# A change to a kernel

A Trainium2 kernel in raw Bass. Each change is traced through the code before it is run; then its result is given, and at the end why.

## The inputs

From the reference program:

~~~python
D_MODEL = 1024
BATCH = 1
SEQ = 512
DEPTH = 2
CHUNK = 64
N_MIXERS = 4
GROUP_WIDTH = D_MODEL // N_MIXERS
MIX_WIDTH = N_MIXERS * GROUP_WIDTH
GM_HEADS = 4
GM_HEAD_DIM = GROUP_WIDTH // GM_HEADS
GM_BLOCK = 128
MLA_HEADS = 4
MLA_NOPE_DIM = 64
MLA_ROPE_DIM = 32
MLA_QK_DIM = MLA_NOPE_DIM + MLA_ROPE_DIM
MLA_V_DIM = GROUP_WIDTH // MLA_HEADS
MLA_Q_RANK = 192
MLA_KV_RANK = 128
ROPE_THETA = 10000.0
ATTN_BLOCK = 128
S5_GROUP = 16
S5_GROUPS = GROUP_WIDTH // S5_GROUP
S5_STATE = 64
S5_DT_MIN = 1e-3
S5_DT_MAX = 1e-1
HG_HEADS = 4
HG_DK = GROUP_WIDTH // HG_HEADS
HG_DV = GROUP_WIDTH // HG_HEADS
D_FF = 2816
CONV_W = 3
DN_ALPHA = (2 * DEPTH) ** 0.25
DN_BETA = (8 * DEPTH) ** -0.25
ADA_SCALE = 0.25
IN_SIZES = (GROUP_WIDTH, GROUP_WIDTH, MLA_Q_RANK, MLA_KV_RANK, MLA_ROPE_DIM,
            GROUP_WIDTH, GROUP_WIDTH, GROUP_WIDTH, GROUP_WIDTH, GROUP_WIDTH)
IN_COLS = sum(IN_SIZES)
IN_SPLITS = tuple(sum(IN_SIZES[:i + 1]) for i in range(len(IN_SIZES) - 1))
~~~

The reference program's inputs, by name, type and shape:

~~~text
x: float32 [1, 512, 1024]
c: float32 [1, 1024]
ln_in_g: float32 [1024]
ln_in_b: float32 [1024]
hg_lb_logits: float32 [2, 256]
w_ada: float32 [2, 1024, 6144]
b_ada: float32 [2, 6144]
w_in: float32 [2, 1024, 2144]
gm_ln_g: float32 [2, 256]
gm_ln_b: float32 [2, 256]
gm_ws: float32 [2, 4, 128, 128]
gm_bs: float32 [2, 4, 128]
mla_q_norm: float32 [2, 192]
mla_kv_norm: float32 [2, 128]
mla_w_uq: float32 [2, 192, 384]
mla_w_ukv: float32 [2, 128, 512]
s5_a_re: float32 [2, 16, 64]
s5_a_im: float32 [2, 16, 64]
s5_b_re: float32 [2, 16, 64, 16]
s5_b_im: float32 [2, 16, 64, 16]
s5_c_re: float32 [2, 16, 16, 64]
s5_c_im: float32 [2, 16, 16, 64]
s5_d: float32 [2, 256]
s5_log_step: float32 [2, 16]
s5_w_glu: float32 [2, 256, 256]
s5_b_glu: float32 [2, 256]
hg_norm_g: float32 [2, 256]
merge_g: float32 [2, 1024]
w_out: float32 [2, 1024, 1024]
ln1_g: float32 [2, 1024]
ln1_b: float32 [2, 1024]
w_up: float32 [2, 1024, 5632]
conv_w: float32 [2, 3, 5632]
conv_b: float32 [2, 5632]
w_down: float32 [2, 2816, 1024]
ln2_g: float32 [2, 1024]
ln2_b: float32 [2, 1024]
~~~

## The kernel

This version passes the check below. Parts that the changes do not touch are left out, as marked.

~~~python
from contextlib import ExitStack
import concourse.bass as bass
from concourse import mybir
F32 = mybir.dt.float32
F32R = mybir.dt.float32r
I32 = mybir.dt.int32
ALU = mybir.AluOpType
ACT = mybir.ActivationFunctionType
AX_X = mybir.AxisListType.X
P = 128
D = 1024
T = 512
L = 2
KD = D // P
NB = T // P
CHUNK = 64
NCH = T // CHUNK
GW = 256
CT = GW // P
QR = 192
QH = QR // 2
ROPE = 32
NOPE = 64
QK = NOPE + ROPE
HEADS = 4
HD = 64
ST = 8
DFF = 2816
KF = DFF // P
NP2 = KF // 2
ALPHA = (2 * L) ** 0.25
SCALE = float(QK) ** -0.5
LEVELS = [32, 16, 8, 4, 2, 1]
NEG = -1.0e30
MAGIC = 12582912.0
TWO_PI = 6.283185
(U0, U1, F0, F1, Q0, Q1, I0, I1, G0, G1, CKV, CQ0, CQ1, AV0, AV1, AU0, AU1) = range(17)
NPROJ = 17
ORDER = [("win", j) for j in range(NPROJ)] + [("out", m) for m in range(KD)] + \
    [("up", m) for m in range(2 * KF)] + [("down", k) for k in range(KF)]
POS = {c: n for n, c in enumerate(ORDER)}
RING = 4
AHEAD = RING - 1
SLOT = KD * P
NCHUNK = len(ORDER)
NVIRT = -(-NCHUNK // RING) * RING
SLOT_TOTAL = [len(range(s, NCHUNK, RING)) for s in range(RING)]
FIRST_OUT, FIRST_UP, FIRST_DOWN = POS[("out", 0)], POS[("up", 0)], POS[("down", 0)]
NSPLIT = NCHUNK - FIRST_OUT
SCRATCH = 24064
MOD_L = 48
MOD_PRE = MOD_BODY = L * MOD_L // (L + 1)
MOD_EARLY = 8
ARING = 2
assert MOD_PRE * (L + 1) == L * MOD_L and MOD_PRE % ARING == 0
DOWN_DONE = [KD - 1] + list(range(KD - 1))
def mods_after(j):
    if j < MOD_EARLY // 2:
        return range(2 * j, 2 * j + 2)
    if 6 <= j < 6 + ST:
        return range(MOD_EARLY + 3 * (j - 6), MOD_EARLY + 3 * (j - 5))
    return range(0)
PA = [("b_ada", 48), ("gm_g", GW), ("gm_b", GW), ("gm_ws", HEADS * P), ("gm_bs", CT * P),
      ("q_norm", 2), ("kv_norm", 1), ("w_uq", 2 * HEADS * QK), ("w_uqs", 2 * HEADS * ROPE), ("w_ukv", 2 * GW),
      ("s5_are", CT * 64), ("s5_aim", CT * 64), ("s5_ls", CT * 64), ("s5_bre", CT * 64), ("s5_bim", CT * 64),
      ("s5_cre", ST * 16), ("s5_cim", ST * 16), ("s5_sre", ST), ("s5_sim", ST), ("s5_sls", ST),
      ("s5_d", CT), ("w_glu", CT * GW), ("b_glu", CT), ("hg_lb", CT * L), ("hg_sel", CT * L), ("hg_g", CT),
      ("merge", KD), ("ln1_g", KD), ("ln1_b", KD)]
PB = [("conv_w", 3 * 2 * KF), ("conv_b", 2 * KF), ("ln2_g", KD), ("ln2_b", KD), ("ln2_a", 1)]
CF = [("rope_c", T), ("rope_s", T), ("iota", T), ("reset", T), ("ident", P), ("ones", P), ("head", 2), ("nhead", 2),
      ("pair", 2), ("half_pi", 1), ("mask_q", P), ("mask_k", P), ("levels", 7 * P), ("lng", KD), ("lnb", KD)]
def offsets(pack):
    at, o = {}, 0
    for name, n in pack:
        at[name] = (o, n)
        o += n
    return at, o
PA_AT, PA_N = offsets(PA)
PB_AT, PB_N = offsets(PB)
CF_AT, CF_N = offsets(CF)
def trunk(nc, x, consts, c_row, par_a, par_b, w_ada, w_in, w_out, w_up, w_down, out):
    ctx = ExitStack()
    with ctx:
        def sb(name, shape, dt=F32):
            return ctx.enter_context(nc.sbuf_tensor(name, shape, dt))
        banks = [ctx.enter_context(nc.psum_tensor(f"bank{i}", [P, T], F32)) for i in range(8)]
        def twins(name, shape):
            with nc.sbuf_tensor(name, shape, F32) as plain:
                pass
            return plain, sb(name + "_r", shape, F32R)
        xa = sb("xa", [P, KD, T])
        hm, hm_r = twins("hm", [P, KD, T])
        ym, ym_r = twins("ym", [P, KD, T])
        ring, ring_r = twins("ring", [P, RING, SLOT])
        ada = sb("ada", [P, ARING, D])
        silu_c = sb("silu_c", [P, D])
        mods = sb("mods", [P, L * MOD_L])
# ... lines 98 to 100 left out
        mod = sb("mod", [P, 40])
        s1c = sb("s1c", [P, KD])
        s2c = sb("s2c", [P, KD])
        g1p = sb("g1p", [P, KD])
        g2p = sb("g2p", [P, KD])
        ga = sb("ga", [P, 2, KD])
        st = sb("st", [P, 64])
        small = sb("small", [P, 96])
        scr, scr_r = twins("scr", [P, SCRATCH])
        idle = sb("idle", [P, 128])
        taken = [0]
        def carve(n, at=None):
            a = taken[0] if at is None else at
            if at is None:
                taken[0] += n
            assert a + n <= SCRATCH, a + n
            return scr[:, a:a + n]
        def tiles(ap, n, w=T):
            return ap.rearrange("p (n w) -> p n w", w=w)
# ... lines 120 to 158 left out
        hf = tiles(carve(KF * T, 0), KF)
        cv0 = wh0 + RING * SLOT
        cv = tiles(carve(6 * T, cv0), 6)
        hs0 = cv0 + 6 * T
        hs = tiles(scr_r[:, hs0:hs0 + 4 * T], 4)
        assert hs0 + 4 * T <= taken[0] - 2 * T and taken[0] == SCRATCH
        def sems(*names):
            return {n: ctx.enter_context(nc.semaphore(n)) for n in names}
        ada_in = [ctx.enter_context(nc.semaphore(f"ada_in{i}")) for i in range(ARING)]
        landed = [ctx.enter_context(nc.semaphore(f"landed{i}")) for i in range(RING)]
        S = {
            **sems("const_in", "para_in", "parb_in", "x_in", "chunk_used", "c_in", "layer_done", "mixers_done", "out_done"),
            **sems("dve_chain", "act_chain", "pool_chain"),
# ... lines 172 to 174 left out
            **sems("s5_ang", "s5_trig", "s5_par", "s5_turn", "s5_tab", "s5_b", "s5_pin", "s5_bp", "s5_pout", "s5_h", "s5_c",
                   "s5_y", "s5_gelu", "s5_glu", "s5_gate", "s5_done"),
# ... lines 177 to 185 left out
        def p_a(name, a=0, n=None):
            o, w = PA_AT[name]
            return pa[:, o + a:o + (w if n is None else a + n)]
        def p_b(name, a=0, n=None):
            o, w = PB_AT[name]
            return pb[:, o + a:o + (w if n is None else a + n)]
        def c_f(name, a=0, n=None):
            o, w = CF_AT[name]
            return cf[:, o + a:o + (w if n is None else a + n)]
        ident = c_f("ident")
        ones = c_f("ones")
# ... lines 197 to 200 left out
        def idle_col():
            carried[0] += 1
            return idle[:, carried[0] - 1:carried[0]]
        def wait_apart(eng, s, value):
            eng.wait_ge(s, value)
            carry[eng]()
        class Chain:
            def __init__(self, eng, s, per_layer):
                self.eng, self.s, self.per, self.l, self.n, self.base = eng, s, per_layer, 0, 0, 0
            def post(self, ins):
                self.n += 1
                ins.then_inc(self.s, 1)
                return ins
            def settle(self):
                self.eng.wait_ge(self.s, self.l * self.per + (self.base + self.n))
            def settle_apart(self):
                wait_apart(self.eng, self.s, self.l * self.per + (self.base + self.n))
            def link(self, ins):
                self.post(ins)
                self.settle()
            def layer(self, l):
                self.base, self.n, self.l = self.base + self.n, 0, l
            def close(self, ins):
                assert self.per > self.n, self.n
                ins.then_inc(self.s, self.per - self.n)
        @block.sync
        def _(sp):
            sp.dma_start(silu_c[:, :], c_row).then_inc(S["c_in"], 16)
            sp.dma_start(cf[:, :], consts).then_inc(S["const_in"], 16)
            sp.dma_start(xa[:, :, :], x).then_inc(S["x_in"], 16)
            for i in range(MOD_PRE):
                if i >= ARING:
                    sp.wait_ge(S["ada_used"], i - ARING + 1)
                sp.dma_start(ada[:, i % ARING, :], w_ada[0, i]).then_inc(ada_in[i % ARING], 16)
            with sp.Fori(0, L) as l:
                sp.wait_ge(S["mixers_done"], l + 1)
                sp.dma_start(pa[:, :], par_a[l]).then_inc(S["para_in"], 16)
                def load(n):
                    kind, j = ORDER[n]
                    sp.wait_ge(S["chunk_used"], l * NVIRT + (n + 1))
                    src = {"win": w_in, "out": w_out, "up": w_up, "down": w_down}[kind]
                    sp.dma_start(ring[:, n % RING, :], src[l, j]).then_inc(landed[n % RING], 16)
                for n in range(FIRST_UP):
                    load(n)
                    if n == 4:
                        sp.wait_ge(S["layer_done"], l + 1)
                        sp.dma_start(pb[:, :], par_b[l]).then_inc(S["parb_in"], 16)
                    for i in mods_after(n):
                        sp.wait_ge(S["ada_used"], l * MOD_BODY + (MOD_PRE + i - ARING + 1))
                        sp.dma_start(ada[:, i % ARING, :], w_ada[l + 1, i]).then_inc(ada_in[i % ARING], 16)
                used0 = sp.snap(l * NVIRT + (FIRST_UP + 1))
                with sp.Fori(0, NP2) as i:
                    used = sp.snap(used0 + i * 4)
                    need = [used] + [sp.snap(used + r) for r in range(1, 4)]
                    for r in range(4):
                        n = FIRST_UP + r
                        sp.wait_ge(S["chunk_used"], need[r])
                        sp.dma_start(ring[:, n % RING, :], w_up[l, i * 4 + r]).then_inc(landed[n % RING], 16)
                for n in range(FIRST_DOWN, NCHUNK):
                    load(n)
            sp.wait_ge(S["ln_x"], (2 * L + 1) * KD)
            sp.dma_start(out, xa[:, :, :]).then_inc(S["out_done"], 16)
            sp.wait_ge(S["out_done"], 16)
        @block.tensor
        def _(pe):
            mm = nc.tensor.matmul
            carry[pe] = lambda: mm(banks[7][:, 63:64], ones, ones[:, 0:1], start=True, stop=True)
            def chunk(l, n):
                need = l * (16 * SLOT_TOTAL[n % RING]) + 16 * (n // RING + 1)
                pe.wait_ge(landed[n % RING], need)
                return ring[:, n % RING, :].rearrange("p (k m) -> p k m", m=P)
            def parts(n):
                return [a[:, n % RING, :].rearrange("p (k m) -> p k m", m=P) for a in (wh, ring_r)]
            def thrice(dst, w_hi, w_lo, x_hi, x_lo, start, stop):
                first = mm(dst, w_hi, x_hi, start=start, stop=False)
                mm(dst, w_lo, x_hi, start=False, stop=False)
                return first, mm(dst, w_hi, x_lo, start=False, stop=stop)
            def row_stats(src, nk, rows, col, rhs):
                w = rhs.shape[-1]
                for b in range(NB):
                    for k in range(nk):
                        last = mm(banks[7][:, col + w * b:col + w * (b + 1)], src[0:rows, k, b * P:(b + 1) * P],
                                  rhs, start=(k == 0), stop=(k == nk - 1))
                return last
            def norm_stats(before, n, k):
                pe.wait_ge(S["ln_sq"], before * KD + (n + 1))
                for src, col in ((xa, 64), (hm, 68)):
                    for b in range(NB):
                        last = mm(banks[7][:, col + b:col + b + 1], src[:, k, b * P:(b + 1) * P], ones[:, 0:1],
                                  start=(n == 0 and col + b == 64), stop=(n == KD - 1), skip_group_check=True)
                if n == KD - 1:
                    last.then_inc(S["ln_stat"], 1)
            def norm_spread(n):
                pe.wait_ge(S["ln_diag"], n)
                for r in range(2):
                    last = mm(banks[r][:, :], ones, dg[:, r, :], start=True, stop=True)
                last.then_inc(S["ln_bcast"], 1)
# ... lines 298 to 302 left out
            with pe.Fori(0, L) as l:
                for k in range(KD):
                    pe.wait_ge(S["h_ready"], (2 * l) * KD + (k + 1))
                def s5_b(t):
                    if t == 0:
                        pe.wait_ge(S["s5_par"], 1 + l)
                        pe.wait_ge(S["proj_out"], l * NPROJ + U1 + 1)
                    else:
                        pe.wait_ge(S["s5_pin"], l * ST + t)
                    c, q = t // 4, t % 4
                    rows = slice(32 * q, 32 * q + 32)
                    for r in range(2):
                        last = mm(banks[2 + r][:, :], bd[rows, r, c, :], ym[rows, 4 + c, :], start=True, stop=True,
                                  tile_position=(32 * q, 0))
                    last.then_inc(S["s5_b"], 1)
                def s5_c(t):
                    pe.wait_ge(S["s5_h"], l * ST + (t + 1))
                    c, q = t // 4, t % 4
                    rows = slice(32 * q, 32 * q + 32)
                    for r in range(2):
                        last = mm(banks[4 + c][rows, :], cbd[:, r, t, :], hh[:, r, :], start=(r == 0), stop=(r == 1))
                    last.then_inc(S["s5_c"], 1)
# ... lines 325 to 458 left out
                def scores(i):
                    h, b = i // NB, i % NB
                    if i == 0:
                        pe.wait_ge(S["q_out"], l * HEADS + HEADS)
                        pe.wait_ge(S["v_out"], l * NB + NB)
                        pe.wait_ge(S["k_out"], l * HEADS + HEADS)
                    if i >= 2:
                        pe.wait_ge(S["sc_exp"], l * 16 + i - 1)
                    mm(banks[i % 2][:, 0:(b + 1) * P], qh[0:QK, h, b * P:(b + 1) * P], kt[0:QK, h, 0:(b + 1) * P],
                       start=True, stop=False, skip_group_check=True)
                    mm(banks[i % 2][:, b * P:(b + 1) * P], c_f("mask_q")[0:1, :], c_f("mask_k")[0:1, :], start=False,
                       stop=True, skip_group_check=True).then_inc(S["sc_mm"], 1)
                def turn(i):
                    b = i % NB
                    pe.wait_ge(S["sc_norm"], l * 16 + i + 1)
                    if i >= 2:
                        pe.wait_ge(S["pt_out"], l * 16 + i - 1)
                    for k in range(b + 1):
                        last = nc.tensor.transpose(banks[2 + i % 2][:, k * P:(k + 1) * P], pp[:, i % 2, k * P:(k + 1) * P],
                                                   ident)
                    last.then_inc(S["pt_mm"], 1)
                def values(i):
                    h, b = i // NB, i % NB
                    pe.wait_ge(S["pt_out"], l * 16 + i + 1)
                    for k in range(b + 1):
                        last = mm(banks[4 + h // 2][64 * (h % 2):64 * (h % 2) + 64, b * P:(b + 1) * P],
                                  vb[:, k, h * HD:(h + 1) * HD], ptt[:, i % 2, k * P:(k + 1) * P],
                                  start=(k == 0), stop=(k == b))
                    last.then_inc(S["pv_mm"], 1)
# ... lines 488 to 529 left out
                with pe.Fori(0, NP2) as i:
                    for r in range(4):
# ... lines 532 to 539 left out
                        last.then_inc(S["up_mm"], 1)
                def down(k, slot, half, f_need, w_need):
                    pe.wait_ge(S["f_lo"], f_need)
                    pe.wait_ge(S["w_lo"], w_need)
# ... lines 544 to 561 left out
                pe.wait_ge(S["ln_sq"], (2 * l + 2) * KD + 1)
                mm(banks[7][:, 63:64], ones, ones[:, 0:1], start=True, stop=True).then_inc(S["chunk_used"], NVIRT - NCHUNK)
                for n, k in enumerate(DOWN_DONE):
                    norm_stats(2 * l + 2, n, k)
                norm_spread(2 * l + 3)
        @block.vector
        def _(v):
            V = nc.vector
            carry[v] = lambda: V.memset(idle_col(), 0.0)
            ch = Chain(v, S["dve_chain"], 1024)
            def norm(n):
# ... lines 573 to 589 left out
                    ch.post(V.tensor_tensor(xa[:, k, :], xa[:, k, :], banks[0][:, :], ALU.mult))
                ch.settle()
                for k in range(KD):
                    V.tensor_tensor(xa[:, k, :], xa[:, k, :], banks[1][:, :], ALU.subtract).then_inc(S["ln_normed"], 1)
            def modulation(f, dst):
                slot = f % ARING
                v.wait_ge(ada_in[slot], 16 * (f // ARING + 1))
                V.scalar_tensor_tensor(ada[:, slot, :], ada[:, slot, :], 1.0, silu_c[:, :], ALU.mult, ALU.mult,
                                       accum_out=dst).then_inc(S["ada_used"], 1)
            def modulation_body(l, i):
                slot = i % ARING
                v.wait_ge(ada_in[slot], l * (16 * MOD_BODY // ARING) + 16 * ((MOD_PRE + i) // ARING + 1))
                V.scalar_tensor_tensor(ada[:, slot, :], ada[:, slot, :], 1.0, silu_c[:, :], ALU.mult, ALU.mult,
                                       accum_out=mods[:, bass.ds(l * MOD_BODY + (MOD_PRE + i), 1)])\
                    .then_inc(S["ada_used"], 1)
            def rows_rstd(n_stat, n_sd, cols, width, inv_n, eps, dst):
                v.wait_ge(S["r_stat"], n_stat)
                V.tensor_scalar(st[:, dst:dst + width], banks[7][:, cols:cols + width], inv_n, eps, ALU.mult, ALU.add)\
                    .then_inc(S["r_var"], 1)
                v.wait_ge(S["r_sd"], n_sd)
                ch.link(V.reciprocal(st[:, dst:dst + width], st[:, dst:dst + width]))
            def diagonals(r, cols, last_inc):
                for b in range(NB):
                    ins = V.tensor_scalar(dg[:, r, b * P:(b + 1) * P], ident, st[:, cols[b]:cols[b] + 1], None, ALU.mult)
                if last_inc:
                    ins.then_inc(S["r_diag"], 1)
            v.wait_ge(S["const_in"], 16)
            V.tensor_scalar(ga[:, :, :], c_f("lng", 0, 2 * KD).rearrange("p (a b) -> p a b", a=2), ALPHA, None, ALU.mult)\
# ... lines 618 to 622 left out
            for i in range(2 * KD, MOD_PRE):
                modulation(i, mods[:, i:i + 1])
            V.memset(small[:, 88:89], 0.0).then_inc(S["up_conv"], 4)
            V.memset(small[:, 89:90], 0.0).then_inc(S["up_h"], 2)
            V.memset(small[:, 90:91], 0.0).then_inc(S["mixers_done"], 1)
            V.memset(small[:, 91:92], 0.0).then_inc(S["layer_done"], 1)
            with v.Fori(0, L) as l:
                ch.layer(l)
                v.wait_ge(S["ln_x"], (2 * l + 1) * KD)
                v.wait_ge(S["para_in"], 16 * l + 16)
                W = lambda i: sp_[:, i * P:(i + 1) * P]
                are, aim = p_a("s5_are"), p_a("s5_aim")
                v.wait_ge(S["s5_ang"], 3 * l + 1)
                ch.post(V.tensor_tensor(W(1), W(0), are, ALU.mult))
                ch.post(V.tensor_tensor(W(2), W(0), aim, ALU.mult))
# ... lines 638 to 644 left out
                ch.link(V.scalar_tensor_tensor(W(3), W(3), MAGIC, W(2), ALU.subtract, ALU.subtract))
                V.scalar_tensor_tensor(W(4), W(3), -1.0, W(3), ALU.mult, ALU.max).then_inc(S["s5_ang"], 1)
                v.wait_ge(S["s5_trig"], l + 1)
                ch.post(V.tensor_tensor(W(6), W(5), W(6), ALU.mult))
# ... lines 649 to 687 left out
                lb, omlb = small[:, 40:42], small[:, 42:44]
                ch.post(V.tensor_tensor(small[:, 44:46], lg[:, :, 0], lg[:, :, 1], ALU.max))
                ch.settle()
                for j in range(L):
                    ins = V.tensor_tensor(small[:, 46 + 2 * j:48 + 2 * j], lg[:, :, j], small[:, 44:46], ALU.subtract)
                ins.then_inc(S["s5_par"], 1)
                v.wait_ge(S["s5_ang"], 3 * l + 3)
                ch.link(V.tensor_tensor(small[:, 50:52], small[:, 46:48], small[:, 48:50], ALU.add))
                ch.link(V.reciprocal(small[:, 50:52], small[:, 50:52]))
                ch.link(V.tensor_tensor(small[:, 52:54], small[:, 48:50], small[:, 50:52], ALU.mult))
                sel = p_a("hg_sel").rearrange("p (c j) -> p c j", j=L)
                ch.link(V.tensor_tensor(lb, small[:, 52:54], sel[:, :, 1], ALU.mult))
                ch.link(V.tensor_scalar(omlb, lb, -1.0, 1.0, ALU.mult, ALU.add))
                v.wait_ge(S["ada_used"], l * MOD_BODY + MOD_PRE)
                ch.post(V.tensor_tensor(mod[:, 0:16], mods[:, bass.ds(l * MOD_L, 16)], p_a("b_ada", 0, 16), ALU.add))
                ch.settle()
                V.tensor_scalar(s1c[:, :], mod[:, 8:16], 1.0, 1.0 / ALPHA, ALU.add, ALU.mult).then_inc(S["mod_ready"], 1)
                def s5_in(t):
                    v.wait_ge(S["s5_b"], l * ST + t + 1)
                    v.wait_ge(S["s5_tab"], l * ST + t + 1)
                    if t:
                        v.wait_ge(S["s5_bp"], l * ST + t)
                    ch.post(V.tensor_tensor(pin[:, 0, :], banks[2][:, :], cos_t[:, t, :], ALU.mult))
                    ch.post(V.tensor_tensor(pin[:, 1, :], banks[3][:, :], sin_t[:, t, :], ALU.mult))
                    ch.post(V.tensor_tensor(pin[:, 2, :], banks[3][:, :], cos_t[:, t, :], ALU.mult))
                    ch.settle()
                    V.tensor_tensor(pin[:, 3, :], banks[2][:, :], sin_t[:, t, :], ALU.mult).then_inc(S["s5_pin"], 1)
# ... lines 715 to 727 left out
                def s5_skip(c):
                    v.wait_ge(S["s5_c"], l * ST + 4 * c + 4)
                    V.scalar_tensor_tensor(ym[:, 4 + c, :], ym[:, 4 + c, :], p_a("s5_d", c, 1), banks[4 + c][:, :],
                                           ALU.mult, ALU.add).then_inc(S["s5_y"], 1)
# ... lines 732 to 737 left out
                            modulation_body(l, MOD_EARLY + 3 * t + i)
                    if t:
                        s5_out(t - 1)
                s5_skip(0)
                s5_skip(1)
                v.wait_ge(S["ada_used"], l * MOD_BODY + (MOD_PRE + MOD_BODY))
                ch.post(V.tensor_tensor(mod[:, 16:40], mods[:, bass.ds(l * MOD_L + 16, 24)], p_a("b_ada", 16, 24), ALU.add))
                ch.post(V.tensor_tensor(g2p[:, :], mods[:, bass.ds(l * MOD_L + 40, 8)], p_a("b_ada", 40, 8), ALU.add))
                ch.settle()
                ch.post(V.tensor_scalar(g2p[:, :], g2p[:, :], 1.0, None, ALU.add))
                ch.post(V.tensor_scalar(g1p[:, :], mod[:, 16:24], 1.0, None, ALU.add))
                V.tensor_scalar(s2c[:, :], mod[:, 32:40], 1.0, 1.0 / ALPHA, ALU.add, ALU.mult).then_inc(S["mod_ready"], 1)
                V.tensor_scalar(ga[:, :, :], p_a("ln1_g", 0, 2 * KD).rearrange("p (a b) -> p a b", a=2), ALPHA, None,
                                ALU.mult).then_inc(S["ln_par"], 1)
                v.wait_ge(S["proj_out"], l * NPROJ + F1 + 1)
                for c in range(CT):
                    ch.post(V.tensor_scalar(bc[:, c, :], sg[:, c, :], omlb[:, c:c + 1], lb[:, c:c + 1], ALU.mult, ALU.add))
                ch.settle()
                for c in range(CT):
                    ch.post(V.tensor_scalar(kc[:, c, :], bc[:, c, :], -1.0, 1.0, ALU.mult, ALU.add))
                ch.settle()
# ... lines 759 to 763 left out
                    ch.post(V.tensor_tensor_scan(bc[:, c, :], c_f("reset"), sg[:, c, :], 0.0, ALU.mult, ALU.add))
# ... lines 765 to 864 left out
                ch.post(V.tensor_tensor(kk, kk, c_f("rope_c")[NOPE:QK, :], ALU.mult))
                ch.post(V.tensor_tensor(ks, ks, c_f("rope_s")[NOPE:QK, :], ALU.mult))
# ... lines 867 to 871 left out
                    ch.post(V.tensor_tensor(qh[0:QK, h, :], banks[2 * (h % 2)][0:QK, :], c_f("rope_c")[0:QK, :], ALU.mult))
# ... lines 873 to 877 left out
                def softmax_max(i):
                    b = i % NB
                    v.wait_ge(S["sc_mm"], l * 16 + i + 1)
                    ch.link(V.tensor_reduce(st[:, 48 + i % 2:49 + i % 2], banks[i % 2][:, 0:(b + 1) * P], AX_X, ALU.max))
                    if i >= 2:
                        v.wait_ge(S["sc_exp"], l * 16 + i - 1)
                    V.tensor_scalar(st[:, 50 + i % 2:51 + i % 2], st[:, 48 + i % 2:49 + i % 2], -SCALE, None, ALU.mult).then_inc(S["sc_max"], 1)
                def softmax_norm(i):
                    b = i % NB
                    v.wait_ge(S["sc_exp"], l * 16 + i + 1)
                    ch.link(V.reciprocal(st[:, 54 + i % 2:55 + i % 2], st[:, 52 + i % 2:53 + i % 2]))
                    V.tensor_scalar(pp[:, i % 2, 0:(b + 1) * P], pp[:, i % 2, 0:(b + 1) * P], st[:, 54 + i % 2:55 + i % 2],
                                    None, ALU.mult).then_inc(S["sc_norm"], 1)
# ... lines 891 to 913 left out
                    ch.post(V.tensor_tensor(avt[:, b, :], avt[:, b, :], p_a("gm_g"), ALU.mult))
                ch.settle()
                for b in range(NB):
                    ins = V.tensor_tensor(avt[:, b, :], avt[:, b, :], p_a("gm_b"), ALU.add)
# ... lines 918 to 922 left out
                        ch.post(V.tensor_tensor(kc[:, c, cols], banks[2 + c][:, cols], p_a("gm_bs", c * P, P), ALU.add))
# ... lines 924 to 977 left out
                def inner_low(half, tile, need):
                    v.wait_ge(S["f_hi"], need)
                    V.tensor_tensor(hs[:, 2 + half, :], tile, hs[:, half, :].bitcast(F32), ALU.subtract).then_inc(S["f_lo"], 1)
# ... lines 981 to 990 left out
                norm(2 * l + 3)
                V.memset(small[:, 94:95], 0.0).then_inc(S["layer_done"], 1)
                ch.close(V.memset(idle_col(), 0.0))
        @block.scalar
        def _(a):
            A = nc.scalar.activation
            carry[a] = lambda: A(idle_col(), c_f("half_pi"), ACT.Identity)
            ch = Chain(a, S["act_chain"], 256)
            def norm_square(before, n, k):
                if before is not None:
                    a.wait_ge(S["resid"], before + (n + 1))
                A(hm[:, k, :], xa[:, k, :], ACT.Square).then_inc(S["ln_sq"], 1)
            def norm(n):
                a.wait_ge(S["ln_var"], n)
                A(st[:, 8:12], st[:, 8:12], ACT.Sqrt).then_inc(S["ln_sd"], 1)
                a.wait_ge(S["ln_par"], n)
                for k in range(KD):
                    a.wait_ge(S["ln_normed"], (n - 1) * KD + (k + 1))
                    A(xa[:, k, :], xa[:, k, :], ACT.Identity, scale=ga[:, 0, k:k + 1], bias=ga[:, 1, k:k + 1])\
                        .then_inc(S["ln_x"], 1)
            a.wait_ge(S["const_in"], 16)
            a.wait_ge(S["c_in"], 16)
            A(silu_c[:, :], silu_c[:, :], ACT.Silu).then_inc(S["silu_ready"], 1)
            a.wait_ge(S["x_in"], 16)
            for k in range(KD):
                norm_square(None, k, k)
            norm(1)
            def weights_high(l, q):
                n = FIRST_OUT + q
                a.wait_ge(landed[n % RING], l * (16 * SLOT_TOTAL[n % RING]) + 16 * (n // RING + 1))
                A(wh[:, n % RING, :], ring[:, n % RING, :], ACT.Identity).then_inc(S["w_hi"], 1)
            with a.Fori(0, L) as l:
                ch.layer(l)
                W = lambda i: sp_[:, i * P:(i + 1) * P]
                a.wait_ge(S["para_in"], 16 * l + 16)
                A(W(0), p_a("s5_ls"), ACT.Exp)
                A(small[:, 24:32], p_a("s5_sls"), ACT.Exp).then_inc(S["s5_ang"], 1)
                a.wait_ge(S["s5_ang"], 3 * l + 2)
                A(W(5), W(1), ACT.Exp)
                A(small[:, 32:40], small[:, 0:8], ACT.Exp)
                A(W(6), W(4), ACT.Sin, scale=-TWO_PI, bias=c_f("half_pi"))
                A(W(7), W(3), ACT.Sin, scale=-TWO_PI).then_inc(S["s5_trig"], 1)
                for t in range(ST):
                    a.wait_ge(S["s5_turn"], l * ST + t + 1)
                    ch.link(A(cos_t[:, t, :], sin_t[:, t, :], ACT.Abs))
                    A(sin_t[:, t, :], sin_t[:, t, :], ACT.Sin, scale=-TWO_PI)
                    A(cos_t[:, t, :], cos_t[:, t, :], ACT.Sin, scale=-TWO_PI, bias=c_f("half_pi")).then_inc(S["s5_tab"], 1)
                a.wait_ge(S["s5_par"], l + 1)
                A(small[:, 46:50], small[:, 46:50], ACT.Exp).then_inc(S["s5_ang"], 1)
                for j in range(NPROJ):
                    a.wait_ge(S["proj_mm"], l * NPROJ + j + 1)
                    bank = banks[j % 2]
                    tok = bank[:, :].rearrange("p (b n) -> p b n", n=P)
                    if j in (U0, U1):
                        A(ym[:, 4 + j - U0, :], bank[:, :], ACT.Identity).then_inc(S["proj_out"], 1)
                    elif j in (F0, F1):
                        A(sg[:, j - F0, :], bank[:, :], ACT.Sigmoid).then_inc(S["proj_out"], 1)
# ... lines 1048 to 1051 left out
                    elif j in (G0, G1):
                        A(ym[:, 6 + j - G0, :], bank[:, :], ACT.Sigmoid).then_inc(S["proj_out"], 1)
                    elif j == CKV:
                        A(ckv[:, 0, :], bank[:, :], ACT.Identity).then_inc(S["proj_out"], 1)
# ... lines 1056 to 1060 left out
                    else:
                        A(ym[:, j - AU0, :], bank[:, :], ACT.Gelu_apprx_tanh).then_inc(S["proj_out"], 1)
                for c in range(CT):
                    a.wait_ge(S["s5_y"], l * CT + c + 1)
                    A(ym[:, 4 + c, :], ym[:, 4 + c, :], ACT.Gelu_apprx_tanh).then_inc(S["s5_gelu"], 1)
                a.wait_ge(S["s5_glu"], l + 1)
                A(pout[:, 0, :], banks[0][:, :], ACT.Sigmoid, bias=p_a("b_glu", 0, 1))
# ... lines 1068 to 1074 left out
                A(qe[:, 0, :], bc[:, 0, :], ACT.Exp)
                A(qe[:, 1, :], bc[:, 1, :], ACT.Exp).then_inc(S["hg_exp"], 1)
                a.wait_ge(S["hg_ktr"], l + 1)
                A(ketok[:, 0, :], banks[2][:, :], ACT.Identity)
                A(ketok[:, 1, :], banks[3][:, :], ACT.Identity).then_inc(S["hg_ktok"], 1)
                for s in range(2 * len(LEVELS)):
                    a.wait_ge(S["hg_larg"], l * 12 + s + 1)
                    A(ee[:, s % 2, :], ee[:, s % 2, :], ACT.Exp).then_inc(S["hg_lexp"], 1)
                a.wait_ge(S["hg_omm"], l + 1)
                A(ke[:, 0, :], banks[4][:, :], ACT.Square)
# ... lines 1085 to 1093 left out
                for h in range(HEADS):
                    a.wait_ge(S["k_mm"], l * HEADS + h + 1)
                    A(kt[0:NOPE, h, :], banks[4 + h % 2][0:NOPE, :], ACT.Identity).then_inc(S["k_out"], 1)
                for b in range(NB):
                    a.wait_ge(S["v_mm"], l * NB + b + 1)
                    A(vb[:, b, :], (banks[6] if b % 2 == 0 else banks[4])[:, 0:GW], ACT.Identity).then_inc(S["v_out"], 1)
                def soft_exp(i):
                    b = i % NB
                    a.wait_ge(S["sc_max"], l * 16 + i + 1)
                    if i >= 2:
                        a.wait_ge(S["pt_mm"], l * 16 + i - 1)
                        a.wait_ge(S["sc_norm"], l * 16 + i - 1)
                    A(pp[:, i % 2, 0:(b + 1) * P], banks[i % 2][:, 0:(b + 1) * P], ACT.Exp, scale=SCALE,
                      bias=st[:, 50 + i % 2:51 + i % 2], accum_out=st[:, 52 + i % 2:53 + i % 2]).then_inc(S["sc_exp"], 1)
                def turned(i):
                    b = i % NB
                    a.wait_ge(S["pt_mm"], l * 16 + i + 1)
                    if i >= 2:
                        a.wait_ge(S["pv_mm"], l * 16 + i - 1)
                    A(ptt[:, i % 2, 0:(b + 1) * P], banks[2 + i % 2][:, 0:(b + 1) * P], ACT.Identity).then_inc(S["pt_out"], 1)
# ... lines 1114 to 1135 left out
                for k in range(KD):
                    a.wait_ge(S["y_out"], l * KD + (k + 1))
                    A(yh[:, k, :], ym[:, k, :], ACT.Identity).then_inc(S["y_hi"], 1)
                for m in range(KD):
                    weights_high(l, AHEAD + m)
# ... lines 1141 to 1143 left out
                with a.Fori(0, NP2) as i:
                    for r in range(4):
# ... lines 1146 to 1148 left out
                        A(cv[:, r, :], banks[2 + r][:, :], ACT.Identity, scale=pb[:, bass.ds(m * 3 + (o + 2), 1)],
                          bias=pb[:, bass.ds(m + ob, 1)]).then_inc(S["up_tap"], 1)
                        if r % 2:
                            a.wait_ge(S["up_conv"], l * (2 * KF) + i * 4 + r + 1 + 4)
# ... lines 1153 to 1156 left out
                def inner_high(half, tile, need):
                    if need is not None:
                        wait_apart(a, S["down_mm"], need)
                    A(hs[:, half, :], tile, ACT.Identity).then_inc(S["f_hi"], 1)
# ... lines 1161 to 1181 left out
        def _(g):
            G = nc.gpsimd
            carry[g] = lambda: G.tensor_tensor(idle_col(), c_f("half_pi"), c_f("half_pi"), ALU.add)
            g.wait_ge(S["const_in"], 16)
            ch = Chain(g, S["pool_chain"], 64)
            def modulate(l, which, scale, shift):
                for k in range(KD):
                    if k == 0:
                        g.wait_ge(S["mod_ready"], 2 * l + (which + 1))
                    wait_apart(g, S["ln_x"], (2 * l + which) * KD + (k + 1))
                    G.tensor_scalar(hm[:, k, :], xa[:, k, :], scale[:, k:k + 1], shift[:, k:k + 1], ALU.mult, ALU.add)\
                        .then_inc(S["h_ready"], 1)
            with g.Fori(0, L) as l:
                ch.layer(l)
                wait_apart(g, S["s5_ang"], 3 * l + 2)
                for t in range(ST):
                    ch.post(G.tensor_scalar(cos_t[:, t, :], c_f("iota"), small[:, 8 + t:9 + t], 0.0, ALU.mult, ALU.add))
                    ch.settle_apart()
                    ch.post(G.tensor_scalar(sin_t[:, t, :], cos_t[:, t, :], 1.0, MAGIC, ALU.mult, ALU.add))
                    ch.settle_apart()
                    ch.link(G.tensor_scalar(sin_t[:, t, :], sin_t[:, t, :], 1.0, -MAGIC, ALU.mult, ALU.add))
                    G.tensor_tensor(sin_t[:, t, :], sin_t[:, t, :], cos_t[:, t, :], ALU.subtract).then_inc(S["s5_turn"], 1)
                modulate(l, 0, s1c, mod[:, 0:8])
                def add_in(t):
                    g.wait_ge(S["s5_pin"], l * ST + (t + 1))
                    if t:
                        g.wait_ge(S["s5_pout"], l * ST + t)
                    G.tensor_tensor(bp[:, 0, :], pin[:, 0, :], pin[:, 1, :], ALU.add)
                    G.tensor_tensor(bp[:, 1, :], pin[:, 2, :], pin[:, 3, :], ALU.subtract).then_inc(S["s5_bp"], 1)
                def add_out(t):
                    g.wait_ge(S["s5_pout"], l * ST + (t + 1))
                    if t:
                        g.wait_ge(S["s5_c"], l * ST + t)
                    G.tensor_tensor(hh[:, 0, :], pout[:, 0, :], pout[:, 1, :], ALU.subtract)
                    G.tensor_tensor(hh[:, 1, :], pout[:, 2, :], pout[:, 3, :], ALU.add).then_inc(S["s5_h"], 1)
                for t in range(ST + 1):
                    if t < ST:
                        add_in(t)
                    if t:
                        add_out(t - 1)
                G.memset(att[:, :, :], 0.0)
                G.memset(sbd[:, :, :], 0.0).then_inc(S["hg_zero"], 1)
                def weights_low(n, need):
                    g.wait_ge(S["w_hi"], need)
                    G.tensor_tensor(ring_r[:, n % RING, :], ring[:, n % RING, :], wh[:, n % RING, :].bitcast(F32), ALU.subtract)\
                        .then_inc(S["w_lo"], 1)
                for q in range(KD + AHEAD):
                    weights_low(FIRST_OUT + q, l * NSPLIT + (q + 1))
                modulate(l, 1, s2c, mod[:, 24:32])
                q0 = KD + AHEAD
                with g.Fori(0, (NSPLIT - q0) // 4) as i:
                    for r in range(4):
                        weights_low(FIRST_OUT + q0 + r, l * NSPLIT + i * 4 + (q0 + r + 1))
                for q in range(q0 + (NSPLIT - q0) // 4 * 4, NSPLIT):
                    weights_low(FIRST_OUT + q, l * NSPLIT + (q + 1))
                ch.close(G.memset(idle_col(), 0.0))
def kernel(**inputs):
# ... lines 1239 to 1241 left out
    a = {k: np.asarray(v) for k, v in inputs.items()}
    def cols(v):
        return np.swapaxes(v.reshape(*v.shape[:-1], -1, P), -1, -2)
    def chunks(w, nk=KD):
        n = w.shape[2] // P
        return w.reshape(L, nk, P, n, P).transpose(0, 3, 2, 1, 4)
# ... lines 1248 to 1255 left out
    def pad(v):
        out = np.zeros((L, P, v.shape[2]), np.float32)
        out[:, :v.shape[1]] = v
        return out
    wide = lambda v: np.broadcast_to(v.reshape(L, 1, -1), (L, P, v.reshape(L, -1).shape[1]))
    chan = lambda v: np.repeat(v.reshape(L, CT, 8, -1), 16, 2).transpose(0, 2, 1, 3).reshape(L, P, -1)
    stat = lambda v: v.reshape(L, ST, P).transpose(0, 2, 1)
    uq = a["mla_w_uq"].reshape(L, 2, QH, HEADS, QK)
    rot = uq[..., NOPE:]
    uqs = np.concatenate([rot[..., ROPE // 2:], rot[..., :ROPE // 2]], -1)
    ukv = a["mla_w_ukv"].reshape(L, P, HEADS, NOPE + HD)
    ls = a["s5_log_step"]
    par = {
        "b_ada": cols(a["b_ada"]), "gm_g": wide(a["gm_ln_g"]), "gm_b": wide(a["gm_ln_b"]),
        "gm_ws": a["gm_ws"].transpose(0, 3, 1, 2).reshape(L, P, -1),
        "gm_bs": np.repeat(a["gm_bs"].reshape(L, CT, 2, P), HD, 2).transpose(0, 2, 1, 3).reshape(L, P, -1),
        "q_norm": pad(a["mla_q_norm"].reshape(L, 2, QH).transpose(0, 2, 1)), "kv_norm": a["mla_kv_norm"][:, :, None],
        "w_uq": pad(uq.transpose(0, 2, 1, 3, 4).reshape(L, QH, -1)),
        "w_uqs": pad(uqs.transpose(0, 2, 1, 3, 4).reshape(L, QH, -1)),
        "w_ukv": np.concatenate([ukv[..., :NOPE].reshape(L, P, -1), ukv[..., NOPE:].reshape(L, P, -1)], 2),
# ... lines 1276 to 1300 left out
    head = np.stack([p // 64 == g for g in range(2)], 1).astype(float)
    const = {
        "rope_c": rc, "rope_s": rs, "iota": np.tile(t, (P, 1)), "reset": np.tile(t % CHUNK != 0, (P, 1)),
        "ident": np.eye(P), "ones": np.ones((P, P)), "head": head, "nhead": 0.0 - head,
        "pair": np.stack([(p // 16) % 2 == g for g in range(2)], 1), "half_pi": np.full((P, 1), 1.5707963),
        "mask_q": np.tile(p < CHUNK, (P, 1)), "mask_k": np.tile(np.where(p >= CHUNK, NEG, 0.0), (P, 1)),
    }
    s_, t_ = p[:, None], p[None, :]
    const["levels"] = np.stack([(s_ // (2 * w) == t_ // (2 * w)) & (s_ % (2 * w) < w) & (t_ % (2 * w) >= w)
                                for w in LEVELS] + [s_ == t_], 1)
    const = {k: v.astype(np.float32) for k, v in const.items()}
    const.update(lng=cols(a["ln_in_g"]), lnb=cols(a["ln_in_b"]))
    consts = np.concatenate([const[n].reshape(P, w) for n, w in CF], 1)
    arrays = {
        "x": np.swapaxes(a["x"][0].T.reshape(KD, P, T), 0, 1), "consts": consts,
        "c_row": np.broadcast_to(a["c"], (P, D)), "par_a": pack(PA), "par_b": pack(PB),
        "w_ada": a["w_ada"].swapaxes(1, 2).reshape(L + 1, MOD_BODY, P, D), "w_in": chunks(win),
        "w_out": chunks(a["w_out"]), "w_up": chunks(up), "w_down": a["w_down"].reshape(L, KF, P, D),
# ... lines 1319 to 1321 left out
    for n, v in arrays.items():
# ... lines 1323 to 1326 left out
        args.append(nc.dram_tensor(f"in_{n}", v.shape, mybir.dt.from_np(v.dtype), kind="ExternalInput").ap())
    args.append(nc.dram_tensor("out_0", (P, KD, T), F32, kind="ExternalOutput").ap())
# ... lines 1329 to 1333 left out
~~~

## The check

Each version is built for the chip and then run in the instruction-level simulator with its race detector on. The run must end, and the outputs must be finite and agree with the reference within bounds. A version can fail by a data race, a semaphore race, a deadlock, NaN or inf, wrong values, a read of memory that it has not written, or a refusal by the build. The simulator fills memory that was never written with NaN and refuses most reads of bytes that still belong to an earlier tile.

## Change 1, to the kernel above

~~~diff
--- before.py
+++ after.py
@@ -60,14 +60,14 @@
     if 6 <= j < 6 + ST:
         return range(MOD_EARLY + 3 * (j - 6), MOD_EARLY + 3 * (j - 5))
     return range(0)
-PA = [("b_ada", 48), ("gm_g", GW), ("gm_b", GW), ("gm_ws", HEADS * P), ("gm_bs", CT * P),
+PA = [("gm_g", GW), ("gm_b", GW), ("gm_ws", HEADS * P), ("gm_bs", CT * P),
       ("q_norm", 2), ("kv_norm", 1), ("w_uq", 2 * HEADS * QK), ("w_uqs", 2 * HEADS * ROPE), ("w_ukv", 2 * GW),
       ("s5_are", CT * 64), ("s5_aim", CT * 64), ("s5_ls", CT * 64), ("s5_bre", CT * 64), ("s5_bim", CT * 64),
       ("s5_cre", ST * 16), ("s5_cim", ST * 16), ("s5_sre", ST), ("s5_sim", ST), ("s5_sls", ST),
       ("s5_d", CT), ("w_glu", CT * GW), ("b_glu", CT), ("hg_lb", CT * L), ("hg_sel", CT * L), ("hg_g", CT),
       ("merge", KD), ("ln1_g", KD), ("ln1_b", KD)]
 PB = [("conv_w", 3 * 2 * KF), ("conv_b", 2 * KF), ("ln2_g", KD), ("ln2_b", KD), ("ln2_a", 1)]
-CF = [("rope_c", T), ("rope_s", T), ("iota", T), ("reset", T), ("ident", P), ("ones", P), ("head", 2), ("nhead", 2),
+CF = [("b_ada", L * MOD_L), ("rope_c", T), ("rope_s", T), ("iota", T), ("reset", T), ("ident", P), ("ones", P), ("head", 2), ("nhead", 2),
       ("pair", 2), ("half_pi", 1), ("mask_q", P), ("mask_k", P), ("levels", 7 * P), ("lng", KD), ("lnb", KD)]
 def offsets(pack):
     at, o = {}, 0
@@ -162,6 +162,10 @@
         hs0 = cv0 + 6 * T
         hs = tiles(scr_r[:, hs0:hs0 + 4 * T], 4)
         assert hs0 + 4 * T <= taken[0] - 2 * T and taken[0] == SCRATCH
+        early = [ym[:, 2 * i:2 * i + 2, :].rearrange("p a t -> p (a t)") for i in range(KD // 2)]
+        early += [scr[:, i * D:(i + 1) * D] for i in range((SCRATCH - 2 * T) // D)]
+        early = early[:MOD_PRE - 2 * ARING]
+        early_in = [ctx.enter_context(nc.semaphore(f"early_in{i}")) for i in range(len(early))]
         def sems(*names):
             return {n: ctx.enter_context(nc.semaphore(n)) for n in names}
         ada_in = [ctx.enter_context(nc.semaphore(f"ada_in{i}")) for i in range(ARING)]
@@ -227,9 +231,13 @@
         def _(sp):
             sp.dma_start(silu_c[:, :], c_row).then_inc(S["c_in"], 16)
             sp.dma_start(cf[:, :], consts).then_inc(S["const_in"], 16)
-            sp.dma_start(xa[:, :, :], x).then_inc(S["x_in"], 16)
             for i in range(MOD_PRE):
-                if i >= ARING:
+                if i < len(early):
+                    sp.dma_start(early[i], w_ada[0, i]).then_inc(early_in[i], 16)
+                    if i == 3:
+                        sp.dma_start(xa[:, :, :], x).then_inc(S["x_in"], 16)
+                    continue
+                if i >= len(early) + ARING:
                     sp.wait_ge(S["ada_used"], i - ARING + 1)
                 sp.dma_start(ada[:, i % ARING, :], w_ada[0, i]).then_inc(ada_in[i % ARING], 16)
             with sp.Fori(0, L) as l:
@@ -593,12 +601,16 @@
                     V.tensor_tensor(xa[:, k, :], xa[:, k, :], banks[1][:, :], ALU.subtract).then_inc(S["ln_normed"], 1)
             def modulation(f, dst):
                 slot = f % ARING
-                v.wait_ge(ada_in[slot], 16 * (f // ARING + 1))
-                V.scalar_tensor_tensor(ada[:, slot, :], ada[:, slot, :], 1.0, silu_c[:, :], ALU.mult, ALU.mult,
-                                       accum_out=dst).then_inc(S["ada_used"], 1)
+                if f < len(early):
+                    w = early[f]
+                    v.wait_ge(early_in[f], 16)
+                else:
+                    w = ada[:, slot, :]
+                    v.wait_ge(ada_in[slot], 16 * ((f - len(early)) // ARING + 1))
+                V.scalar_tensor_tensor(w, w, 1.0, silu_c[:, :], ALU.mult, ALU.mult, accum_out=dst).then_inc(S["ada_used"], 1)
             def modulation_body(l, i):
                 slot = i % ARING
-                v.wait_ge(ada_in[slot], l * (16 * MOD_BODY // ARING) + 16 * ((MOD_PRE + i) // ARING + 1))
+                v.wait_ge(ada_in[slot], l * (16 * MOD_BODY // ARING) + 16 * ((MOD_PRE - len(early) + i) // ARING + 1))
                 V.scalar_tensor_tensor(ada[:, slot, :], ada[:, slot, :], 1.0, silu_c[:, :], ALU.mult, ALU.mult,
                                        accum_out=mods[:, bass.ds(l * MOD_BODY + (MOD_PRE + i), 1)])\
                     .then_inc(S["ada_used"], 1)
@@ -691,17 +703,6 @@
                 for j in range(L):
                     ins = V.tensor_tensor(small[:, 46 + 2 * j:48 + 2 * j], lg[:, :, j], small[:, 44:46], ALU.subtract)
                 ins.then_inc(S["s5_par"], 1)
-                v.wait_ge(S["s5_ang"], 3 * l + 3)
-                ch.link(V.tensor_tensor(small[:, 50:52], small[:, 46:48], small[:, 48:50], ALU.add))
-                ch.link(V.reciprocal(small[:, 50:52], small[:, 50:52]))
-                ch.link(V.tensor_tensor(small[:, 52:54], small[:, 48:50], small[:, 50:52], ALU.mult))
-                sel = p_a("hg_sel").rearrange("p (c j) -> p c j", j=L)
-                ch.link(V.tensor_tensor(lb, small[:, 52:54], sel[:, :, 1], ALU.mult))
-                ch.link(V.tensor_scalar(omlb, lb, -1.0, 1.0, ALU.mult, ALU.add))
-                v.wait_ge(S["ada_used"], l * MOD_BODY + MOD_PRE)
-                ch.post(V.tensor_tensor(mod[:, 0:16], mods[:, bass.ds(l * MOD_L, 16)], p_a("b_ada", 0, 16), ALU.add))
-                ch.settle()
-                V.tensor_scalar(s1c[:, :], mod[:, 8:16], 1.0, 1.0 / ALPHA, ALU.add, ALU.mult).then_inc(S["mod_ready"], 1)
                 def s5_in(t):
                     v.wait_ge(S["s5_b"], l * ST + t + 1)
                     v.wait_ge(S["s5_tab"], l * ST + t + 1)
@@ -741,14 +742,21 @@
                 s5_skip(0)
                 s5_skip(1)
                 v.wait_ge(S["ada_used"], l * MOD_BODY + (MOD_PRE + MOD_BODY))
-                ch.post(V.tensor_tensor(mod[:, 16:40], mods[:, bass.ds(l * MOD_L + 16, 24)], p_a("b_ada", 16, 24), ALU.add))
-                ch.post(V.tensor_tensor(g2p[:, :], mods[:, bass.ds(l * MOD_L + 40, 8)], p_a("b_ada", 40, 8), ALU.add))
+                ch.post(V.tensor_tensor(mod[:, 16:40], mods[:, bass.ds(l * MOD_L + 16, 24)], c_f("b_ada")[:, bass.ds(l * MOD_L + 16, 24)], ALU.add))
+                ch.post(V.tensor_tensor(g2p[:, :], mods[:, bass.ds(l * MOD_L + 40, 8)], c_f("b_ada")[:, bass.ds(l * MOD_L + 40, 8)], ALU.add))
                 ch.settle()
                 ch.post(V.tensor_scalar(g2p[:, :], g2p[:, :], 1.0, None, ALU.add))
                 ch.post(V.tensor_scalar(g1p[:, :], mod[:, 16:24], 1.0, None, ALU.add))
                 V.tensor_scalar(s2c[:, :], mod[:, 32:40], 1.0, 1.0 / ALPHA, ALU.add, ALU.mult).then_inc(S["mod_ready"], 1)
                 V.tensor_scalar(ga[:, :, :], p_a("ln1_g", 0, 2 * KD).rearrange("p (a b) -> p a b", a=2), ALPHA, None,
                                 ALU.mult).then_inc(S["ln_par"], 1)
+                v.wait_ge(S["s5_ang"], 3 * l + 3)
+                ch.link(V.tensor_tensor(small[:, 50:52], small[:, 46:48], small[:, 48:50], ALU.add))
+                ch.link(V.reciprocal(small[:, 50:52], small[:, 50:52]))
+                ch.link(V.tensor_tensor(small[:, 52:54], small[:, 48:50], small[:, 50:52], ALU.mult))
+                sel = p_a("hg_sel").rearrange("p (c j) -> p c j", j=L)
+                ch.link(V.tensor_tensor(lb, small[:, 52:54], sel[:, :, 1], ALU.mult))
+                ch.link(V.tensor_scalar(omlb, lb, -1.0, 1.0, ALU.mult, ALU.add))
                 v.wait_ge(S["proj_out"], l * NPROJ + F1 + 1)
                 for c in range(CT):
                     ch.post(V.tensor_scalar(bc[:, c, :], sg[:, c, :], omlb[:, c:c + 1], lb[:, c:c + 1], ALU.mult, ALU.add))
@@ -1030,14 +1038,18 @@
                 A(small[:, 32:40], small[:, 0:8], ACT.Exp)
                 A(W(6), W(4), ACT.Sin, scale=-TWO_PI, bias=c_f("half_pi"))
                 A(W(7), W(3), ACT.Sin, scale=-TWO_PI).then_inc(S["s5_trig"], 1)
-                for t in range(ST):
+                def turning(t):
                     a.wait_ge(S["s5_turn"], l * ST + t + 1)
                     ch.link(A(cos_t[:, t, :], sin_t[:, t, :], ACT.Abs))
                     A(sin_t[:, t, :], sin_t[:, t, :], ACT.Sin, scale=-TWO_PI)
                     A(cos_t[:, t, :], cos_t[:, t, :], ACT.Sin, scale=-TWO_PI, bias=c_f("half_pi")).then_inc(S["s5_tab"], 1)
-                a.wait_ge(S["s5_par"], l + 1)
-                A(small[:, 46:50], small[:, 46:50], ACT.Exp).then_inc(S["s5_ang"], 1)
                 for j in range(NPROJ):
+                    if j < ST // 2:
+                        turning(2 * j)
+                        turning(2 * j + 1)
+                    if j == ST // 2:
+                        a.wait_ge(S["s5_par"], l + 1)
+                        A(small[:, 46:50], small[:, 46:50], ACT.Exp).then_inc(S["s5_ang"], 1)
                     a.wait_ge(S["proj_mm"], l * NPROJ + j + 1)
                     bank = banks[j % 2]
                     tok = bank[:, :].rearrange("p (b n) -> p b n", n=P)
@@ -1186,13 +1198,20 @@
             ch = Chain(g, S["pool_chain"], 64)
             def modulate(l, which, scale, shift):
                 for k in range(KD):
-                    if k == 0:
-                        g.wait_ge(S["mod_ready"], 2 * l + (which + 1))
+                    if k == 0 and which:
+                        g.wait_ge(S["mod_ready"], l + 1)
                     wait_apart(g, S["ln_x"], (2 * l + which) * KD + (k + 1))
                     G.tensor_scalar(hm[:, k, :], xa[:, k, :], scale[:, k:k + 1], shift[:, k:k + 1], ALU.mult, ALU.add)\
                         .then_inc(S["h_ready"], 1)
             with g.Fori(0, L) as l:
                 ch.layer(l)
+                wait_apart(g, S["ada_used"], l * MOD_L + 2 * KD)
+                ch.post(G.tensor_tensor(mod[:, 0:16], mods[:, bass.ds(l * MOD_L, 16)],
+                                        c_f("b_ada")[:, bass.ds(l * MOD_L, 16)], ALU.add))
+                ch.settle_apart()
+                ch.post(G.tensor_scalar(s1c[:, :], mod[:, 8:16], 1.0, 1.0 / ALPHA, ALU.add, ALU.mult))
+                ch.settle_apart()
+                modulate(l, 0, s1c, mod[:, 0:8])
                 wait_apart(g, S["s5_ang"], 3 * l + 2)
                 for t in range(ST):
                     ch.post(G.tensor_scalar(cos_t[:, t, :], c_f("iota"), small[:, 8 + t:9 + t], 0.0, ALU.mult, ALU.add))
@@ -1201,7 +1220,6 @@
                     ch.settle_apart()
                     ch.link(G.tensor_scalar(sin_t[:, t, :], sin_t[:, t, :], 1.0, -MAGIC, ALU.mult, ALU.add))
                     G.tensor_tensor(sin_t[:, t, :], sin_t[:, t, :], cos_t[:, t, :], ALU.subtract).then_inc(S["s5_turn"], 1)
-                modulate(l, 0, s1c, mod[:, 0:8])
                 def add_in(t):
                     g.wait_ge(S["s5_pin"], l * ST + (t + 1))
                     if t:
@@ -1266,7 +1284,7 @@
     ukv = a["mla_w_ukv"].reshape(L, P, HEADS, NOPE + HD)
     ls = a["s5_log_step"]
     par = {
-        "b_ada": cols(a["b_ada"]), "gm_g": wide(a["gm_ln_g"]), "gm_b": wide(a["gm_ln_b"]),
+        "gm_g": wide(a["gm_ln_g"]), "gm_b": wide(a["gm_ln_b"]),
         "gm_ws": a["gm_ws"].transpose(0, 3, 1, 2).reshape(L, P, -1),
         "gm_bs": np.repeat(a["gm_bs"].reshape(L, CT, 2, P), HD, 2).transpose(0, 2, 1, 3).reshape(L, P, -1),
         "q_norm": pad(a["mla_q_norm"].reshape(L, 2, QH).transpose(0, 2, 1)), "kv_norm": a["mla_kv_norm"][:, :, None],
@@ -1309,7 +1327,7 @@
     const["levels"] = np.stack([(s_ // (2 * w) == t_ // (2 * w)) & (s_ % (2 * w) < w) & (t_ % (2 * w) >= w)
                                 for w in LEVELS] + [s_ == t_], 1)
     const = {k: v.astype(np.float32) for k, v in const.items()}
-    const.update(lng=cols(a["ln_in_g"]), lnb=cols(a["ln_in_b"]))
+    const.update(b_ada=cols(a["b_ada"].reshape(-1)), lng=cols(a["ln_in_g"]), lnb=cols(a["ln_in_b"]))
     consts = np.concatenate([const[n].reshape(P, w) for n, w in CF], 1)
     arrays = {
         "x": np.swapaxes(a["x"][0].T.reshape(KD, P, T), 0, 1), "consts": consts,
~~~

### Trace

1. Hunks in order.
 - `b_ada` moves from `PA` (48 columns) to the front of `CF` (96 columns).
 - New: `early` views over `ym` and `scr`, plus one `early_in` semaphore per view.
 - Sync fills `early` first; `x` is issued after `i == 3`.
 - `modulation` gets a new source and new counts, `modulation_body` a new count.
 - On the vector engine, the `lb`/`omlb` block moves below `s5_skip(1)`; `mod[:, 0:16]`, `s1c` and one `mod_ready` leave.
 - The scalar engine spreads `turning` over j = 0..3, and `s5_par` is awaited at j = 4.
 - Pool builds `mod[:, 0:16]` and `s1c`, and runs `modulate(l, 0, ...)` before the turns.
 - Host packing follows.

2. Sizes. MOD_PRE = 2*48//3 = 32. `early` has 4 views of `ym` (2*512 = 1024 words each) and (24064-1024)//1024 = 22 of `scr`, 26 in all; the cut at 32-4 = 28 removes none. The last view ends at word 22528. Each shape is [P, 1024], the shape of `w_ada[0, i]`.

3. Ring counts. For i = 26, 27 there is no wait, and slots 0 and 1 are fresh. At i = 28 the wait is `ada_used` >= 27, so f = 26 has left slot 0. For i = 31 it is 30, so f = 29 has left slot 1. Readers: f = 26 waits 16 on slot 0, f = 27 waits 16 on slot 1, f = 28 waits 32, f = 30 waits 48. Body i = 0 in layer 0: 16*((6+0)//2+1) = 64, the fourth fill of slot 0 after 26, 28, 30. Body i = 31: 16*(37//2+1) = 304, and slot 1 has 3+16 = 19 fills. Layer 1 adds 256, which is 16 fills per slot. Each ring DMA into a slot waits for the previous use, so partial completions of two fills cannot mix. The counts hold.

4. Can anything touch the `early` bytes while they hold `w_ada`? The scalar engine's first scratch write, `A(W(0), p_a("s5_ls"), ACT.Exp)`, waits `para_in`. That DMA waits `mixers_done` >= 1, raised by a vector memset after `for i in range(2 * KD, MOD_PRE)`. Pool's first scratch write is behind `s5_ang` >= 2, hence behind that too. `ym[:, 4]` is written after `proj_mm`, which needs a ring chunk, and Sync loads chunks only after the same `mixers_done` wait. All 26 reads therefore precede reuse.

5. `norm(1)` uses `dg` in the prologue. Its carve is left out; the bound `SCRATCH - 2 * T` and the older assertion `hs0 + 4 * T <= taken[0] - 2 * T` agree with a final 2*T region for it, which starts at 23040, above 22528. The body of `norm` is partly left out too.

6. Space. The four large tensors take 65536 B, `ada` 8192, `silu_c` 4096, `mods` 384, `scr` 96256, `idle` 512, and the small ones 992. After the change PA_N = 4289 (17156 B), PB_N = 193 (772 B), CF_N = 3575 (14300 B), if lines 98 to 100 hold those three. The sum is 208196 B against about 208 KiB. The growth is 192 B, so it fits. The 26 extra semaphores go against the 256 on the core, of which some are reserved; the printed names are below the difference.

7. Bias data. `b_ada` flattened has 96 groups of 128, so `cols` gives [128, 96]. Column l*48 + f matches `mods[:, l*48 + f]`, since `w_ada` is cut as 3*32 consecutive row blocks. The readers on Vector and Pool index with `l * MOD_L`. `const_in` is awaited on both engines.

8. Pool's new block. Layer 0 waits `ada_used` >= 16, which covers f = 0..15, counted in queue order by Vector alone. Layer 1 waits 64 = 32+32, the count that covers mods 48..63. `mod` is followed by `settle_apart` before `s1c` reads it, and another settle precedes `modulate`. All operands are SBUF, as Pool requires. The chain has 24+2 = 26 posts against 64, so `close` adds 38. The two printed readers of `mod[:, 0:16]` and `s1c` are Pool's own. Vector writes `mod[:, 16:40]`, which is disjoint.

9. Is `hm` overwritten too soon with the wait on `mod_ready` gone? Write k waits `ln_x` >= 2*l*KD + k + 1. Those increments follow `ln_normed`, hence the statistics matmuls that read `hm`. In layer 1 the value is 17 at k = 0, the first output of norm 3, after the up matmuls and the squares. Ordered.

10. `mod_ready` now rises once per layer; `which` = 1 waits l+1. That is 1 in layer 0 and 2 in layer 1, and `s2c` and `mod[:, 24:32]` precede the increment through `ch.settle()` and the single queue.

11. Does the scalar reorder deadlock? At j = 0 it needs `s5_turn` 1 and 2. Pool reaches them after `modulate`, which needs only `ln_x`, then `s5_ang` 3l+2, which Vector raises without any projection. At j = 1 to 3 tables 2..7 follow. `s5_b(0)` needs `proj_out` 2 and `s5_in(0)` needs table 1, done at j = 0. The placement of `s5_b` among projections is left out; the body modulations from `MOD_EARLY` on, loaded after j = 6 onward, suggest one t per late j, when all eight tables exist. At j = 4 `s5_par` comes from Vector's parameter phase, which used to precede every projection output and so cannot need one. No cycle appears.

12. `lb` now waits `s5_ang` 3l+3 after `s5_skip(1)`; the increment comes at j = 4. `small[:, 46:50]` is settled by `s5_par` before Exp, and the printed lines show no other use of columns 40 to 53 in between. `bc` is the first printed user of `lb`, and comes after it.

13. One order did disappear: outputs j = 0..3 used to follow `s5_par`. `ym[:, 4:6]` is its own tensor. `sg` at j = 2, 3 is a scratch carve whose place is left out; were it laid over `sp_`, Vector's remaining parameter work would race with it. No printed line shows such an overlay.

14. `idle_col` gains three Pool columns: the printed Pool calls become 37 of 128, with fewer on the other engines as printed.

15. Weighing: no printed line gives a fault. The riskiest new access is `w_ada` landing in `scr` and `ym`; the `mixers_done` memset after the last `modulation`, which gates `para_in` and the chunk loads, closes it. The remaining doubt is the unseen placement of `sg` and of the PE interleave. The forecast is a pass.

Verdict before the run: it passes the check (chance of passing: 77 in 100).

### Result

The version passed the check.

## Why change 1 passed

A near version failed with a semaphore race:

~~~text
SemaphoreRace: DVE (I-2709) waits for semaphore $100 ada_in0 >= 16, which can be met by SP (I-54) (incremented it to 16) and also by SP (I-79) (incremented it to 208): on hardware the wait may pass after either.
~~~

From that version to this one:

~~~diff
--- before.py
+++ after.py
@@ -166,4 +166,5 @@
         early += [scr[:, i * D:(i + 1) * D] for i in range((SCRATCH - 2 * T) // D)]
         early = early[:MOD_PRE - 2 * ARING]
+        early_in = [ctx.enter_context(nc.semaphore(f"early_in{i}")) for i in range(len(early))]
         def sems(*names):
             return {n: ctx.enter_context(nc.semaphore(n)) for n in names}
@@ -233,5 +234,5 @@
             for i in range(MOD_PRE):
                 if i < len(early):
-                    sp.dma_start(early[i], w_ada[0, i]).then_inc(ada_in[i % ARING], 16)
+                    sp.dma_start(early[i], w_ada[0, i]).then_inc(early_in[i], 16)
                     if i == 3:
                         sp.dma_start(xa[:, :, :], x).then_inc(S["x_in"], 16)
@@ -601,10 +602,14 @@
             def modulation(f, dst):
                 slot = f % ARING
-                v.wait_ge(ada_in[slot], 16 * (f // ARING + 1))
-                w = early[f] if f < len(early) else ada[:, slot, :]
+                if f < len(early):
+                    w = early[f]
+                    v.wait_ge(early_in[f], 16)
+                else:
+                    w = ada[:, slot, :]
+                    v.wait_ge(ada_in[slot], 16 * ((f - len(early)) // ARING + 1))
                 V.scalar_tensor_tensor(w, w, 1.0, silu_c[:, :], ALU.mult, ALU.mult, accum_out=dst).then_inc(S["ada_used"], 1)
             def modulation_body(l, i):
                 slot = i % ARING
-                v.wait_ge(ada_in[slot], l * (16 * MOD_BODY // ARING) + 16 * ((MOD_PRE + i) // ARING + 1))
+                v.wait_ge(ada_in[slot], l * (16 * MOD_BODY // ARING) + 16 * ((MOD_PRE - len(early) + i) // ARING + 1))
                 V.scalar_tensor_tensor(ada[:, slot, :], ada[:, slot, :], 1.0, silu_c[:, :], ALU.mult, ALU.mult,
                                        accum_out=mods[:, bass.ds(l * MOD_BODY + (MOD_PRE + i), 1)])\
~~~

The easiest place to break was the prefetch: Sync issues 26 `early` transfers (4 views of `ym`, 22 of `scr`) with no wait between them. On one semaphore, a count of 16 could not say which transfer had landed.

In the near version they were posted on `ada_in[i % ARING]`, 13 per semaphore. Thirteen increments of 16 make 208, the value in the message. The waiting DVE instruction, with `ada_in0 >= 16`, is the one of `modulation` with f = 0, since the near version's `16 * (f // ARING + 1)` gives 16 on slot 0 for no other f and `modulation_body` starts at 272; the first and the thirteenth transfer could both help meet it.

This version posts each on its own `early_in[i]` and waits `v.wait_ge(early_in[f], 16)`. The ring then restarts its count at `f - len(early)`: f = 26 and 27 wait 16, f = 28 waits 32. From i = 28, `sp.wait_ge(S["ada_used"], i - ARING + 1)` keeps one transfer in flight per slot semaphore. `modulation_body` subtracts `len(early)` too, so its first wait is 64, the fourth fill.

The passing kernel before the change had that `ada_used` wait on every reuse. The message states the rule, and the Trainium skill's DMA page agrees: transfers in flight that share a semaphore can fill a count early, so each slot in flight that is waited for by itself needs its own. On trn2 the near version could read stale bytes; not run there.

The trace in hindsight. The forecast was right. Step 15 rests it most on the `mixers_done` gate of step 4. In step 3 the ring counts (16, 32, 48, 64, 304, plus 256 in layer 1) recount correctly, and the step states that two fills of a slot cannot mix. The trace left the main risk half examined: `early_in` is listed in step 1 and its 26 semaphores are counted in step 6, with no test of the 26 unordered transfers.

The 208196 B and the 37 Pool columns also recount.

Step 5 rested on a guess about where `dg` lies; step 6 on lines 98 to 100; step 11 on the unseen order of `s5_b`; step 13 on the unseen place of `sg`. The pass settles for the simulator that none of these raised a fault in this version; it says nothing of a chip.

To carry over. When a change lets DMAs run ahead without the wait that spaced them, check that each transfer in flight has its own semaphore, or that, for every wait on a shared one, each transfer the wait does not count is ordered after the wait or after the transfers it counts, and recount every later wait on the semaphore whose early increments moved away.
